# A change to a kernel

A Trainium2 kernel in Tile. Each change is traced through the code before it is run; then its result is given, and at the end why.

## The inputs

From the reference program:

~~~python
D_MODEL = 1024
BATCH = 1
SEQ = 512
DEPTH = 2
GRID_W = 64
CTX_LEN = 256
CONV_WIDTH = 512
CONV_TAPS = 3
HG_WIDTH = 512
HG_HEADS = 4
HG_HEAD_DIM = HG_WIDTH // HG_HEADS
MIX_WIDTH = CONV_WIDTH + HG_WIDTH
PROJ_WIDTH = 3 * CONV_WIDTH + 5 * HG_WIDTH
PROJ_SPLITS = (CONV_WIDTH, 2 * CONV_WIDTH, 3 * CONV_WIDTH, 3 * CONV_WIDTH + HG_WIDTH, 3 * CONV_WIDTH + 2 * HG_WIDTH, 3 * CONV_WIDTH + 3 * HG_WIDTH, 3 * CONV_WIDTH + 4 * HG_WIDTH)
CTX_STATE_LO = 3 * CONV_WIDTH + HG_WIDTH
CTX_STATE_HI = 3 * CONV_WIDTH + 4 * HG_WIDTH
CHUNK = 16
N_GROUPS = 4
EXPERTS_PER_GROUP = 8
N_EXPERTS = N_GROUPS * EXPERTS_PER_GROUP
TOP_K = 2
D_EXPERT = 512
ROUTE_BLOCK = 128
N_MOD = 6
NORM_EPS = 1e-6
kernel_name = 'hybrid_conv_hgrn2_hmoe_dit'
_first_inputs = setup_inputs
_narrow_inputs = setup_inputs
~~~

The reference program's inputs, by name, type and shape:

~~~text
x: float32 [1, 512, 1024]
c: float32 [1, 1024]
ctx: float32 [1, 256, 1024]
c_ctx: float32 [1024]
norm_w: float32 [2, 2, 1024]
w_ada: float32 [2, 1024, 6144]
b_ada: float32 [2, 6144]
w_in: float32 [2, 1024, 4096]
conv_w: float32 [2, 3, 512]
conv_norm_w: float32 [2, 512]
hg_lb: float32 [2, 2, 512]
hg_norm_w: float32 [2, 128]
w_out: float32 [2, 1024, 1024]
w_rg: float32 [2, 1024, 4]
b_rg: float32 [2, 4]
w_re: float32 [2, 1024, 32]
b_re: float32 [2, 32]
w_e_gu: float32 [2, 32, 1024, 1024]
w_e_down: float32 [2, 32, 512, 1024]
final_norm_w: float32 [1024]
~~~

## The kernel

This version passes the check below. Parts that the changes do not touch are left out, as marked.

~~~python
import math
from contextlib import ExitStack
import concourse.bass as bass
import concourse.tile as tile
from concourse import mybir
from concourse.bass import ds
from concourse._compat import with_exitstack
F32 = mybir.dt.float32
F32R = mybir.dt.float32r
I32 = mybir.dt.int32
BF = mybir.dt.bfloat16
AF = mybir.ActivationFunctionType
OP = mybir.AluOpType
AX = mybir.AxisListType.X
PSUM = bass.MemoryType.PSUM
DRAM = bass.MemoryType.DRAM
D = 1024
SEQ = 512
CTX = 256
TOK = SEQ + CTX
GRID = 64
EPS = 1e-6
NLT = SEQ // 128
NCT = CTX // 128
def vw(ap, off, dims):
    return bass.AP(tensor=ap.tensor, offset=ap.offset + off, ap=[list(ap.ap[0])] + [list(d) for d in dims])
class Backbone:
    def __init__(self, tc, io, out, dbg=None):
        self.tc, self.nc, self.io, self.out, self.dbg = tc, tc.nc, io, out, dbg or {}
    def setup(self, consts, tmp, ps, dram, stp):
        nc, io = self.nc, self.io
        self.modr = [dram.tile([2, 6 * D], F32, name=f"modr{l}") for l in range(2)]
        self.rows = rows = tmp.tile([128, 128], F32, name="rows")
        nc.gpsimd.memset(rows, 0.0)
        q = nc.sync
        def put(r, src):
            q.dma_start(rows[r:r + src.shape[0], :], src)
# ... lines 38 to 44 left out
        jp = tmp.tile([128, 128], I32, name="jp")
        nc.gpsimd.iota(jp, pattern=[[1, 128]], base=0, channel_multiplier=-1)
        self.ident = consts.tile([128, 128], F32, name="ident")
        nc.vector.tensor_scalar(self.ident, jp, 0.0, None, op0=OP.is_equal)
        self.ones1 = consts.tile([128, 1], F32, name="ones1")
        nc.vector.memset(self.ones1, 1.0)
        self.nhalf = consts.tile([128, 8], F32, name="nhalf")
        nc.vector.memset(self.nhalf, -0.5)
        pt = ps.tile([128, 512], F32, name="pS", bufs=2)
        nc.tensor.transpose(pt[:, :128], rows, self.ident)
        self.cols = cols = consts.tile([128, 128], F32, name="cols")
        nc.vector.tensor_copy(cols, pt[:, :128])
        sg = tmp.tile([128, 16], F32, name="sgc")
        nc.scalar.activation(sg, cols[:, :16], AF.Sigmoid)
        self.sT = stp.tile([128, 8, 32], F32, name="sT")
# ... lines 60 to 62 left out
        lb = tmp.tile([128, 8, 8], F32, name="lbt")
        lbo = consts.tile([128, 2, 8], F32, name="lbo")
# ... lines 65 to 79 left out
        io32 = tmp.tile([128, 2, 32], I32, name="io32")
# ... lines 81 to 83 left out
        self.mask = mask = consts.tile([128, 5, 32], I32, name="mask")
        xr = tmp.tile([128, 32], I32, name="xr")
        nc.vector.tensor_tensor(xr, io32[:, 0, :], io32[:, 1, :], op=OP.bitwise_xor)
        for h in range(5):
            t = tmp.tile([128, 2, 32], I32, name="mkt", bufs=2)
# ... lines 89 to 91 left out
    def setup_router(self, consts, tmp):
        nc = self.nc
        self.L = consts.tile([128, 6, 36], F32, name="L")
        self.G = consts.tile([128, 2, 6], F32, name="G")
        nb = max(self.ncols)
        self.idx64 = consts.tile([128, 2, nb], I32, name="idx64")
        self.idx32 = consts.tile([128, 2, nb], I32, name="idx32")
        self.idx128 = consts.tile([128, 3, 8], I32, name="idx128")
        self.idxs = consts.tile([128, 2, len(self.static[0])], I32, name="idxs")
        self.pf = consts.tile([128, 2, 2, 6], F32, name="pf")
        self.eid = consts.tile([1, 32], I32, name="eid")
        self.prefix = consts.tile([128, 33], F32, name="prefix")
        self.nov = consts.tile([1, 1], I32, name="nov")
        one = self.ident
        self.R2 = consts.tile([128, 36], F32, name="R2")
        nc.vector.tensor_add(self.R2, one[:, 0:36], one[:, 64:100])
        it = tmp.tile([128, 128], I32, name="it")
        nc.gpsimd.iota(it, pattern=[[1, 128]], base=0, channel_multiplier=0)
        self.io128 = consts.tile([128, 128], F32, name="io128")
        nc.vector.tensor_copy(self.io128, it)
        self.w8 = consts.tile([128, 8], F32, name="w8")
        nc.vector.tensor_scalar(self.w8, self.io128[:, :8], -1.0, 8.0, op0=OP.mult, op1=OP.add)
        self.val = consts.tile([128, 2, 6], F32, name="val")
        vi = tmp.tile([128, 2, 6], I32, name="vali")
# ... lines 116 to 120 left out
        self.onesb = consts.tile([128, 128], BF, name="onesb")
        nc.vector.memset(self.onesb, 1.0)
        jp = tmp.tile([128, 128], I32, name="jp2")
        nc.gpsimd.iota(jp, pattern=[[1, 128]], base=0, channel_multiplier=-1)
        self.tri = consts.tile([128, 128], BF, name="tri")
        nc.vector.tensor_scalar(self.tri, jp, 0.0, None, op0=OP.is_gt)
        hp = tmp.tile([128, 1], I32, name="hpi")
        nc.gpsimd.iota(hp, pattern=[[0, 1]], base=0, channel_multiplier=1)
        self.pcol = consts.tile([128, 1], F32, name="pcol")
        nc.vector.tensor_copy(self.pcol, hp)
        self.pcolb = consts.tile([128, 1], BF, name="pcolb")
        nc.vector.tensor_copy(self.pcolb, hp)
        self.off = {}
        for b, sh in ((64, 6), (32, 5)):
            t = tmp.tile([128, 1], I32, name=f"off{b}i")
            nc.vector.tensor_scalar(t, hp, sh, None, op0=OP.logical_shift_right)
            o = consts.tile([128, 2], F32, name=f"off{b}")
# ... lines 138 to 140 left out
        self.thr33 = consts.tile([32, 33], F32, name="thr33")
# ... lines 142 to 144 left out
        t = tmp.tile([32, 2], F32, name="thr")
# ... lines 146 to 149 left out
        self.io33 = consts.tile([32, 33], F32, name="io33")
# ... lines 151 to 153 left out
        for l in range(2):
            rooms = self.rooms[l]
            c = tmp.tile([32, 3], F32, name=f"rank{l}")
            t = tmp.tile([32, 2], F32, name="rankt", bufs=2)
# ... lines 158 to 172 left out
            b = consts.tile([32, 3], BF, name=f"rankb{l}")
            nc.vector.tensor_copy(b, c)
            self.rankb.append(b)
    def nwcol(self, l, i):
        return self.cols[:, 16 + 16 * l + 8 * i:24 + 16 * l + 8 * i]
    def ada_step(self, l, g, k, st, pool, ps, q, bufs):
        nc, io = self.nc, self.io
        if k == 0:
            st["ps"] = ps.tile([128, 512], F32, name="ada", bufs=1)
            row = st["row"] = pool.tile([128, 512], F32, name="adar", bufs=1)
# ... lines 183 to 186 left out
            if g == 2:
                nw = st["nw"] = pool.tile([64, 512], F32, name="adan", bufs=1)
# ... lines 189 to 191 left out
        w = pool.tile([128, 2048], F32, name="adaw", bufs=bufs)
        q.dma_start(w, io["w_ada"][l, 128 * k:128 * k + 128, 2048 * g:2048 * g + 2048])
        for j in range(4):
            nc.tensor.matmul(st["ps"][32 * j:32 * j + 32, :], self.sT[:, k, :], w[:, 512 * j:512 * j + 512],
                             start=k == 0, stop=k == 7)
        if k < 7:
            return
        row = st["row"]
        nc.vector.tensor_add(row, st["ps"], row)
# ... lines 201 to 205 left out
        if g == 0:
            pt = ps.tile([128, 512], F32, name="pS", bufs=2)
# ... lines 208 to 212 left out
    def ada_cols(self, l):
        nc = self.nc
        A = self.modA[l]
        nc.vector.tensor_scalar_add(A, self.modc[l][1], 1.0)
        nc.vector.tensor_mul(A, A, self.nwcol(l, 0).unsqueeze(2).to_broadcast([128, 8, 2]))
    def rstd(self, pool, ss, n, width, bufs=2):
        nc = self.nc
        r = pool.tile([128, 8], F32, name="rs", bufs=bufs)
        nc.vector.tensor_scalar(r[:, :n], ss, 1.0 / width, EPS, op0=OP.mult, op1=OP.add)
        nc.gpsimd.tensor_tensor(r[:, :n], r[:, :n], self.nhalf[:, :n], op=OP.pow)
        return r
    def square(self, x, pool):
        xn = pool.tile([128, D], F32, name="xn", bufs=2)
        ss = pool.tile([128, 1], F32, name="ss", bufs=2)
        self.nc.scalar.activation(xn, x, AF.Square, accum_out=ss)
        return xn, self.rstd(pool, ss, 1, D)
    def normalise(self, x, pool):
        xn, r = self.square(x, pool)
        self.nc.vector.tensor_scalar_mul(xn, x, r[:, :1])
        return xn
    def modulated(self, l, i, H, src, pool):
# ... lines 234 to 236 left out
        m = pool.tile([128, 8, 128], F32, name="mod", bufs=2)
        for k in range(8):
            A = self.modA[l][:, k, s:s + 1]
            B = self.modc[l][0][:, k, s:s + 1]
# ... lines 241 to 251 left out
    def norm_first(self, H, pool, ps):
        nc, io = self.nc, self.io
        XT = pool.tile([128, 8, TOK], F32, name="XT")
        for i in range(6):
            xt = pool.tile([128, D], F32, name="xin", bufs=2)
# ... lines 257 to 259 left out
            for h in range(2):
                pt = ps.tile([128, 512], F32, name="pS", bufs=2)
# ... lines 262 to 266 left out
    def norm_next(self, sq, x, pool, ps):
        nc = self.nc
        xn, r = sq
        nc.vector.tensor_scalar_mul(xn, x, r[:, :1])
        pt = [ps.tile([128, 512], F32, name="pS", bufs=2) for _ in range(2)]
        for k in range(8):
            nc.tensor.transpose(pt[k // 4][:, 128 * (k % 4):128 * (k % 4) + 128], xn[:, 128 * k:128 * k + 128], self.ident)
        return pt
    def split_w(self, src, pool, nat=False, eng=None):
        nc = self.nc
        shp = [2, 512] if nat else [8, 128]
        w = pool.tile([128] + shp, F32, name="raw", bufs=self.raw_bufs)
        nc.sync.dma_start(w, src.rearrange("(k p) f -> p k f", p=128))
        W = pool.tile([128, 2] + shp, F32R, name="hilo", bufs=self.hilo_bufs)
        nc.scalar.copy(W[:, 0], w)
        self.nsplit += 1
        eng = eng or (nc.vector if nat and self.nsplit % 2 else nc.gpsimd)
        eng.tensor_sub(W[:, 1], w, W[:, 0].bitcast(F32))
        return W
    def proj_T(self, W, H, ps, ctx=True):
        nc = self.nc
        for t in ((slice(0, 384), slice(384, 768)) if ctx else (slice(0, 512),)):
            pa = ps.tile([128, 512], F32, name="acc", bufs=3)
            o = pa[:, :t.stop - t.start]
            for k in range(8):
                for wi, hi in ((0, 0), (0, 1), (1, 0)):
                    nc.tensor.matmul(o, W[:, wi, k, :], H[k // 4][:, k % 4, hi, t], start=k == 0 and wi == hi,
                                     stop=k == 7 and wi == 1)
            yield o, t
    def proj_N(self, W, H, i, ps, group=range(4)):
        nc = self.nc
        pa = ps.tile([128, 512], F32, name="acc", bufs=3)
        t = slice(128 * i, 128 * i + 128)
        ks = [2 * u + a for u in group for a in range(2)]
        for k in ks:
            for hi, wi in ((0, 0), (0, 1), (1, 0)):
                nc.tensor.matmul(pa, H[k // 4][:, k % 4, hi, t], W[k // 2][:, wi, k % 2, :], start=k == ks[0] and wi == hi,
                                 stop=k == ks[-1] and hi == 1)
        return pa
    def gates(self, l, hd, pz, t, d, K2, Dk):
        nc = self.nc
        f, k = Dk[:, d, t], K2[:, d, t]
        nc.scalar.activation(f, pz, AF.Sigmoid)
        nc.scalar.activation(k, pz, AF.Sigmoid, scale=-1.0)
        if l == 1:
            c = 4 * d + hd
            nc.vector.tensor_scalar(f, f, self.om1[:, c:c + 1], self.lb1[:, c:c + 1], op0=OP.mult, op1=OP.add)
            nc.vector.tensor_scalar_mul(k, k, self.om1[:, c:c + 1])
    def query(self, l, pq, t, q, Q2, Dk, pool):
        nc = self.nc
        nc.scalar.activation(q[:, t], pq, AF.Sigmoid)
        nc.vector.tensor_mul(q[:, t], pq, q[:, t])
        for d in range(2):
            nc.vector.tensor_mul(Q2[:, 1 - d, t], Dk[:, d, t], q[:, t])
    def head(self, l, hd, K2, Q2, Dk, q, Vn, SG, pool, hg, ps):
        nc = self.nc
        last = l == 1
        TQ = SEQ if last else TOK
        nb = TQ // 128
        A = hg.tile([128, 4, 512], F32, name="Al", bufs=1)
        Ac = None if last else hg.tile([128, 2, 256], F32, name="Ac", bufs=1)
        Kv, Qv, Dv = K2[:], Q2[:], Dk[:]
        def half(t, width, t0, n, b):
            return vw(t, t0, [[2 * b, n // (2 * b)], [width + b, 2], [1, b]])
# ... lines 331 to 343 left out
        KS = pool.tile([128, TQ], F32, name="tmp", bufs=3)
        nc.vector.tensor_add(KS, K2[:, 0, :TQ], K2[:, 1, :TQ])
        red = hg.tile([128, nb, 32], F32, name="red", bufs=1)
        def merged(b):
            KM = pool.tile([128, TQ], F32, name="tmp", bufs=3)
            nc.scalar.copy(vw(KM[:], 0, [[2 * b, TQ // (2 * b)], [b, 2], [1, b]]), half(Kv, TOK, 0, TQ, b))
            return KM
        for lev in range(6):
            b = 2 ** (lev - 1) if lev else 0
            S = ps.tile([128, 512], F32, name="pS", bufs=2)
            KM = merged(b) if lev else KS
# ... lines 355 to 366 left out
        PA = ps.tile([128, 2, 512], F32, name="pA", bufs=1)
        KM = merged(32)
# ... lines 369 to 392 left out
        PA = ps.tile([128, 2, 512], F32, name="pA", bufs=1)
# ... lines 394 to 404 left out
        PA = ps.tile([128, 2, 512], F32, name="pA", bufs=1)
# ... lines 406 to 413 left out
        PT = ps.tile([128, 512], F32, name="pS", bufs=2)
# ... lines 415 to 418 left out
        KT = pool.tile([128, 512], F32, name="tmp", bufs=3)
        nc.scalar.copy(KT, PT)
        PT = ps.tile([128, 512], F32, name="pS", bufs=2)
# ... lines 422 to 425 left out
        S0 = pool.tile([128, 256], F32, name="tmp", bufs=3)
        nc.scalar.copy(S0, PT[:, :256])
        for lat in ((True,) if last else (True, False)):
            n = 4 if lat else 2
            PO = ps.tile([128, 512], F32, name="pS", bufs=2)
# ... lines 431 to 439 left out
            ss = pool.tile([128, 4], F32, name="ss4", bufs=2)
            jk = hg.tile([128, 128], F32, name="red", bufs=1)
# ... lines 442 to 448 left out
    def conv(self, l, cb, H, YC, CS, wcol, pool, wp, ps):
        nc = self.nc
        last = l == 1
        T = SEQ if last else TOK
        t = YC[:, cb, :T]
        W = self.split_w(wcol(4 + cb), wp)
# ... lines 455 to 458 left out
        W = self.split_w(wcol(8 + cb), wp)
        u = pool.tile([128, T], F32, name="tmp", bufs=3)
# ... lines 461 to 463 left out
        nc.scalar.activation(t, u, AF.Copy, scale=w[1])
        def add(o, i, j):
            nc.vector.scalar_tensor_tensor(o, i, w[j], o, op0=OP.mult, op1=OP.add)
# ... lines 467 to 477 left out
        W = self.split_w(wcol(cb), wp)
        sq = pool.tile([128, T], F32, name="tmp", bufs=3)
# ... lines 480 to 485 left out
    def squares(self, CS, ps):
        nc = self.nc
        sq, cb = self.sq
        n = sq.shape[1] // 128
        PO = ps.tile([128, 512], F32, name="pS", bufs=2)
        for i in range(n):
            nc.tensor.matmul(PO[:, i:i + 1], sq[:, 128 * i:128 * i + 128], self.ones1, start=True, stop=True)
        if cb == 0:
            nc.vector.tensor_copy(CS[:, :n], PO[:, :n])
        else:
            nc.vector.tensor_add(CS[:, :n], CS[:, :n], PO[:, :n])
    raw_bufs, hilo_bufs = 2, 4
    nsplit = 0
    def mixer(self, l, ps, st, ms):
        tc, nc, io = self.tc, self.nc, self.io
        last = l == 1
        nt = 4 if last else 6
        T = 128 * nt
        TQ = SEQ if last else TOK
        win = io["w_in"][l]
        def pool(name, side):
            return tc.tile_pool(name=f"{name}{l}", bufs=1, side=side, reuse_waits="tile")
        with pool("hy", "right") as hy, pool("wp", "right") as wp, pool("sg", "right") as sgp:
            HA = hy.tile([128, 4, 2, TOK], F32R, name="HA")
            YC = hy.tile([128, 4, TOK], F32, name="YC")
            HB = hy.tile([128, 4, 2, TOK], F32R, name="HB")
            H = [HA, HB]
            SG = sgp.tile([128, 6, 512], F32, name="SG")
            CS = sgp.tile([128, nt], F32, name="CS")
            vnp = pool("vn", "left")
            Vn = vnp.__enter__().tile([128, 6, 512], F32, name="Vn")
            wcol = lambda f: win[:, 128 * f:128 * f + 128]
            def nat(c, us=range(4), eng=None):
                return [self.split_w(win[256 * u:256 * u + 256, 512 * c:512 * c + 512], wp, True, eng) for u in us]
            def val(W, i):
                nc.scalar.copy(Vn[:, i, :], self.proj_N(W, H, i, ps))
            with pool("p0", "right") as p0:
                if l == 0:
                    XT = self.norm_first(H, p0, ps)
# ... lines 525 to 528 left out
                    W = nat(6)
# ... lines 530 to 532 left out
                else:
                    W = nat(6, range(2), nc.vector)
# ... lines 535 to 554 left out
            with pool("p1", "right") as p1:
# ... lines 556 to 561 left out
                def background(n):
                    for _ in range(n):
                        if ada:
                            self.ada_step(*ada.pop(0), ast, pa, ps, nc.scalar, 2)
                            if not ada:
                                self.ada_cols(1)
                def gate():
                    W = nat(7)
                    for i in range(nt):
                        pv = self.proj_N(W, H, i, ps)
                        g = SG[:, i, :]
                        nc.scalar.activation(g, pv, AF.Sigmoid)
                        nc.vector.tensor_mul(g, pv, g)
                        background(2)
                hs = {}
                def hproj(hd):
                    K2 = hg.tile([128, 2, TOK], F32, name="K2", bufs=2)
                    Q2 = hg.tile([128, 2, TQ], F32, name="Q2", bufs=2)
                    Dk = hg.tile([128, 2, TOK], F32, name="Dk", bufs=2)
                    q = hg.tile([128, TQ], F32, name="q", bufs=1)
                    for d in range(2):
                        W = self.split_w(wcol(16 + 4 * d + hd), wp)
# ... lines 584 to 586 left out
                    W = self.split_w(wcol(12 + hd), wp)
# ... lines 588 to 591 left out
                def chain(hd):
                    self.head(l, hd, *hs[hd], Vn, SG, p1, hg, ps)
                def cv(cb):
                    self.conv(l, cb, H, YC, CS, wcol, p1, wp, ps)
                    background(4)
# ... lines 597 to 610 left out
                if l == 0:
                    self.stp.__exit__(None, None, None)
                    xp = st.enter_context(tc.tile_pool(name="x", bufs=1, side="left", reuse_waits="tile"))
                    self.X = xp.tile([128, 6, D], F32, name="X")
# ... lines 615 to 626 left out
    def spread(self, t, out, ps):
        nc = self.nc
        n = t.shape[0]
        for h in range(0, n, 4):
            p = ps.tile([128, 512], F32, name="acc", bufs=3)
            for r in range(4):
                nc.tensor.matmul(p[:, 128 * r:128 * r + 128], self.ident[:n, h + r:h + r + 1].to_broadcast([n, 128]), t,
                                 start=True, stop=True)
            nc.scalar.copy(out[:, 128 * h:128 * h + 512], p)
    def modrow(self, l, s, m):
        return self.modr[l][s:s + 1, m * D:(m + 1) * D]
    def split_c(self, l, YC, Yc):
        nc = self.nc
        nt = 4 if l else 6
        n = 2
        for g0 in range(0, nt, n):
            sl = slice(128 * g0, 128 * (g0 + n))
            for cb in range(4):
                w = self.cols[:, 72 + 4 * l + cb:73 + 4 * l + cb]
                nc.scalar.activation(Yc[:, cb, 0, sl], YC[:, cb, sl], AF.Copy, scale=w)
                nc.vector.scalar_tensor_tensor(Yc[:, cb, 1, sl], YC[:, cb, sl], w, Yc[:, cb, 0, sl].bitcast(F32),
                                               op0=OP.mult, op1=OP.subtract)
    def split_h(self, l, SG, Yh, ps):
# ... lines 650 to 652 left out
        for g0 in range(0, nt, n):
            sl = slice(128 * g0, 128 * (g0 + n))
            w = self.cols[:, 96 + l:97 + l]
            for hd in range(4):
                pt = ps.tile([128, 512], F32, name="pS", bufs=2)
# ... lines 658 to 664 left out
    def proj_out(self, l, hy, sgp, SG, YC, CS, p2, wp, ps):
        nc, io = self.nc, self.io
        nt = 4 if l else 6
        def wo(g, h):
            return [self.split_w(io["w_out"][l, 256 * u:256 * u + 256, 512 * h:512 * h + 512], wp, True)
                    for u in (2 * g, 2 * g + 1)]
        W = [wo(0, 0), wo(0, 1)]
        wr = p2.tile([128, 8, 64], F32, name="wr")
# ... lines 673 to 675 left out
        br = p2.tile([128, 36], F32, name="br")
        nc.scalar.dma_start(br[:, 0:4], io["b_rg"][l:l + 1, :].to_broadcast([128, 4]))
        nc.scalar.dma_start(br[:, 4:36], io["b_re"][l:l + 1, :].to_broadcast([128, 32]))
        Yc = hy.tile([128, 4, 2, TOK], F32R, name="HA")
        self.split_c(l, YC, Yc)
        Yh = hy.tile([128, 4, 2, TOK], F32R, name="HB")
        self.split_h(l, SG, Yh, ps)
        Y = [Yc, Yh]
        r = p2.tile([128, 8], F32, name="rcv")
        nc.vector.tensor_scalar(r[:, :nt], CS, 1.0 / 512, EPS, op0=OP.mult, op1=OP.add)
        nc.gpsimd.tensor_tensor(r[:, :nt], r[:, :nt], self.nhalf[:, :nt], op=OP.pow)
        W3 = sgp.tile([128, 3, D], F32, name="SG")
        def bc(s, m, name, c=slice(0, D), bufs=1):
            t = p2.tile([128, c.stop - c.start], F32, name=name, bufs=bufs)
            nc.scalar.dma_start(t, self.modr[l][s:s + 1, m * D + c.start:m * D + c.stop].to_broadcast([128, c.stop - c.start]))
            return t
        def part(g, h, i, w, m2):
            p = self.proj_N([None] * (2 * g) + w, Y, i, ps, (2 * g, 2 * g + 1))
            if g:
                nc.vector.tensor_mul(p, p, m2)
            else:
                nc.vector.scalar_tensor_tensor(p, p, r[:, i:i + 1], m2, op0=OP.mult, op1=OP.mult)
            x = self.X[:, i, 512 * h:512 * h + 512]
            nc.vector.tensor_add(x, x, p)
# ... lines 700 to 710 left out
        w3 = hy.tile([128, 3, 2, D], F32, name="HA")
        w1 = hy.tile([128, 2, D], F32, name="YC")
        self.pre.append(self.load_chunks(32 * l + self.static[l][1], range(4), [w3[:, 0], w3[:, 1], w3[:, 2], w1]))
        hTs = [wp.tile([128, 8, 128], F32, name="raw", bufs=self.raw_bufs) for _ in range(2)]
        rows = {}
        for s, tiles in streams:
            m2 = bc(s, 2, "m2", slice(512, 1024), 2)
            ab = wp.tile([128, 2, D], F32, name="hilo", bufs=self.hilo_bufs)
# ... lines 719 to 722 left out
        def chain(i, rs):
# ... lines 724 to 729 left out
            for hh in range(2):
                pt = ps.tile([128, 512], F32, name="pS", bufs=2)
# ... lines 732 to 735 left out
            pl = ps.tile([128, 512], F32, name="pS", bufs=2)
# ... lines 737 to 741 left out
            pl = ps.tile([128, 512], F32, name="pS", bufs=2)
            nc.tensor.matmul(pl[:, :36], lt, self.R2, start=True, stop=True)
            nc.vector.tensor_add(self.L[:, i, :], pl[:, :36], br)
        junk = p2.tile([128, D], F32, name="junk")
        rss = {}
        for i in range(nt + 2):
            if i < nt:
                part(1, 1, i, W[0], rows[i][0])
                ss = p2.tile([128, 1], F32, name="ss", bufs=nt)
                nc.scalar.activation(junk, self.X[:, i, :], AF.Square, accum_out=ss)
                rss[i] = self.rstd(p2, ss, 1, D, nt)
            if i == nt + 1:
                w3 = hy.tile([128, 3, 2, D], F32, name="HB")
# ... lines 755 to 759 left out
    def route(self, l, pool, ps):
        nc = self.nc
        nt = 4 if l else 6
        L = self.L
        ti = iter(range(1000))
        def T(shape, dt=F32, p=128):
            return pool.tile([p] + shape, dt, name=f"r{next(ti)}")
        def tt(o, a, b, op):
            nc.vector.tensor_tensor(o, a, b, op=op)
            return o
        def ts(o, a, s1, s2, o0, o1=None):
            if o1 is None:
                nc.vector.tensor_scalar(o, a, s1, None, op0=o0)
            else:
                nc.vector.tensor_scalar(o, a, s1, s2, op0=o0, op1=o1)
            return o
        def bl(a, n):
            return a.unsqueeze(2).to_broadcast([128, a.shape[1], n])
        def first_max(x, n, m, o):
            tt(o, x, bl(m, n), OP.is_equal)
            tt(o, o, self.w8[:, 8 - n:].unsqueeze(1).to_broadcast([128, nt, n]), OP.mult)
            mx = T([nt])
            nc.vector.reduce_max(mx, o, axis=AX)
            return tt(o, o, bl(mx, n), OP.is_equal)
        def expo(x, n):
            sg = T([2, n])
            nc.scalar.activation(sg[:, 0, :], x, AF.Sigmoid)
            nc.scalar.activation(sg[:, 1, :], x, AF.Sigmoid, scale=-1.0)
            nc.vector.reciprocal(sg[:, 1, :], sg[:, 1, :])
            return tt(sg[:, 0, :], sg[:, 0, :], sg[:, 1, :], OP.mult)
# ... lines 790 to 798 left out
        AP_ = T([2, nt, 32])
        E = AP_[:, 0].rearrange("p t (i g) -> p t i g", g=4)
# ... lines 801 to 811 left out
        A = T([2, nt, 32])
# ... lines 813 to 815 left out
        C = tt(T([nt, 32], BF), A[:, 0], A[:, 1], OP.add)
        PA = ps.tile([128, 2, 512], F32, name="pA", bufs=1)
# ... lines 818 to 832 left out
        NB = self.ncols[l]
# ... lines 834 to 839 left out
        def onehot(o, slot):
            shp = [128, 2 * nt, o.shape[2]]
            return tt(o, self.io128[:, :shp[2]].unsqueeze(1).to_broadcast(shp),
                      slot.rearrange("p c t -> p (c t)").unsqueeze(2).to_broadcast(shp), OP.is_equal)
        def spread(tab, b, n):
            t = pool.tile([64, 2 * NB], F32, name="spr", bufs=2)[:b, :n]
            nc.vector.tensor_copy(t, tab[:b, :n])
            tab = ps.tile([128, 512], F32, name="pS", bufs=2)
            nc.tensor.matmul(tab[:, :n], rep[b], t, start=True, stop=True)
            return tab
        def values(ob, n, o):
            for v in range(2):
                for c in range(2):
                    tt(o[:, v, c], ob[:, c], bl(self.val[:, v, :nt], n), OP.mult)
            return o
        def table(os_, ob, ov, c0, n):
            b = os_.shape[2]
            tab = ps.tile([128, 512], F32, name="pS", bufs=2)
# ... lines 858 to 867 left out
        def index(tab, n, o, b, u, fl):
            f = 128.0 / b
            if l:
                ts(o[:, 0], tab[:, :n], f, self.off[b][:, 0:1], OP.mult, OP.add)
                ts(u, tab[:, :n], 1024.0, None, OP.add)
                return
            ts(fl, tab[:, :n], 512.0 - 1024.0, None, OP.is_ge)
            ts(o[:, 0], tab[:, :n], f, self.off[b][:, 0:1], OP.mult, OP.add)
            nc.vector.tensor_copy(u, tab[:, n:2 * n])
            nc.vector.scalar_tensor_tensor(u, tab[:, :n], 2.0, u, op0=OP.mult, op1=OP.add)
            ts(o[:, 1], u, f, self.off[b][:, 1:2], OP.mult, OP.add)
# ... lines 879 to 902 left out
        OHT = ts(T([32], BF, 32), rk[:32, 0:32], self.pcol[:32, :1], None, OP.is_equal)
        OH = ts(T([32], BF, 32), self.io128[:32, :32], rcol[:, :1], None, OP.is_equal)
# ... lines 905 to 916 left out
        of = T([1], p=32)
# ... lines 918 to 943 left out
        def gated(os_, ob, c0, n, o):
            b = os_.shape[2]
            tab = ps.tile([128, 512], F32, name="pS", bufs=2)
# ... lines 947 to 1009 left out
    def load_chunks(self, e, which, tiles, q=None):
        io = self.io
        wgu = io["w_e_gu"].rearrange("l e d f -> (l e) d f")
        wdn = io["w_e_down"].rearrange("l e d f -> (l e) d f")
        i = slice(e, e + 1) if isinstance(e, int) else ds(e, 1)
        for c, w in zip(which, tiles):
            src, r = (wgu, 256 * c) if c < 4 else (wdn, 256 * (c - 4))
            o = (q or self.nc.sync).dma_start(w, src[i, r:r + 256, :].rearrange("a (k p) f -> p (a k) f", p=128))
            if q is not None:
                self.tc.keep_in_program_order(o)
        return list(tiles)
    def ring(self, n=6):
        out = []
        for _ in range(n):
            pool, name = self.slots.pop(0)
            self.slots.append((pool, name))
            out.append(pool.tile([128, 2, D], F32, name=name))
        return out
    def load_expert(self, e, tiles):
        return self.load_chunks(e, range(6), tiles)
    def scatter(self, yb, idx, rows):
        nc = self.nc
        st = nc.gpsimd.indirect_dma_start(
            out=rows, out_offset=bass.IndirectOffsetOnAxis(ap=idx, axis=0), in_=yb, in_offset=None,
            bounds_check=rows.shape[0] - 1, oob_is_err=False)
        for o in self.scats:
            self.tc.declare_no_dep(st.ins, o.ins, reason="each row is written by one block")
        self.scats.append(st)
    def gather(self, xb, idx, rows):
        self.nc.gpsimd.indirect_dma_start(
            out=xb, out_offset=None, in_=rows, in_offset=bass.IndirectOffsetOnAxis(ap=idx, axis=0),
            bounds_check=rows.shape[0] - 1, oob_is_err=False)
    def rows_in(self, kind, idx, xb, pool, ps):
# ... lines 1043 to 1048 left out
        for a in range(0, w // 128, 4):
            n = min(4, w // 128)
            pt = ps.tile([128, 512], F32, name="pS", bufs=2)
            for j in range(n):
                nc.tensor.transpose(pt[:, 128 * j:128 * j + 128], xb[:, 128 * (a + j):128 * (a + j) + 128], self.ident)
            t = pool.tile([128, 4, 128], F32, name="xT", bufs=self.xT_bufs)
# ... lines 1055 to 1058 left out
    def gate_up(self, kind, xT, c, gu, pg):
        nc = self.nc
        f = 128 // kind
        for k in (2 * c, 2 * c + 1):
            st, sp = k == 0, k == 7
            if f == 1:
                for u in range(2):
                    nc.tensor.matmul(pg[u], xT[k], gu[:, k % 2, 512 * u:512 * u + 512], start=st, stop=sp)
            else:
                w = D // f
                for u in range(f):
                    nc.tensor.matmul(pg[kind * u:kind * u + kind, :w], xT[k], gu[:, k % 2, w * u:w * u + w],
                                     start=st, stop=sp)
    def activate(self, kind, pg, pool, ps):
        nc = self.nc
        hT = pool.tile([128, 4, 128], F32, name="hT", bufs=2)
        if kind == 128:
            h = pool.tile([128, 512], F32, name="au", bufs=2)
            nc.scalar.activation(h, pg[0], AF.Sigmoid)
            nc.vector.tensor_mul(h, pg[0], h)
            nc.vector.tensor_mul(h, pg[1], h)
            pt = ps.tile([128, 512], F32, name="pS", bufs=2)
            for j in range(4):
                nc.tensor.transpose(pt[:, 128 * j:128 * j + 128], h[:, 128 * j:128 * j + 128], self.ident)
            nc.scalar.copy(hT.rearrange("p a b -> p (a b)"), pt)
            return [hT[:, k, :] for k in range(4)]
        f = 128 // kind
        w = D // f
        au = pool.tile([128, 512], F32, name="au", bufs=2)
        nc.scalar.copy(au[:, :w], pg[:, :w])
        pt = ps.tile([128, 512], F32, name="pS", bufs=2)
        for j in range(w // 128):
            nc.tensor.transpose(pt[:, 128 * j:128 * j + 128], au[:, 128 * j:128 * j + 128], self.ident)
        pv = pt[:, :w].rearrange("p (j u s) -> p j u s", u=2, s=64)
        hT = vw(hT[:], 0, [[64, w // 128], [1, 64]])
        nc.scalar.activation(hT, pv[:, :, 0, :], AF.Sigmoid)
        nc.vector.tensor_mul(hT, pv[:, :, 0, :], hT)
        nc.vector.tensor_mul(hT, pv[:, :, 1, :], hT)
        if f == 2:
            return [hT[:, k, :] for k in range(4)]
        return [hT[:, k % 2, 32 * (k // 2):32 * (k // 2) + 32] for k in range(4)]
    def down(self, kind, hT, dn, idx, pool, ps):
        nc = self.nc
        f = 128 // kind
        w = D // f
        if len(idx) == 2:
            return self.down_here(kind, hT, dn, idx, pool, ps)
        idx, g0, g1 = idx
        def scale(pr, o, c):
            nc.scalar.activation(ms[pr, :o], self.m5s[pr, 1, c], AF.Copy, scale=g1[pr])
            nc.vector.scalar_tensor_tensor(ms[pr, :o], self.m5s[pr, 0, c], g0[pr], ms[pr, :o], op0=OP.mult, op1=OP.add)
        if f == 1:
            for h in range(2):
                c = slice(512 * h, 512 * h + 512)
                ms = pool.tile([128, 512], F32, name="au", bufs=2)
                scale(slice(0, 128), 512, c)
                py = ps.tile([128, 512], F32, name="acc", bufs=3)
                for k in range(4):
                    nc.tensor.matmul(py, hT[k], dn[k // 2][:, k % 2, c], start=k == 0, stop=k == 3)
                yb = pool.tile([128, 512], F32, name="ys", bufs=4)
                nc.vector.tensor_mul(yb, py, ms)
                self.scatter(yb, idx[h], self.yb.rearrange("t (f d) -> (t f) d", f=2))
            return
        ms = pool.tile([128, 512], F32, name="au", bufs=2)
        for u in range(f):
            scale(slice(kind * u, kind * u + kind), w, slice(w * u, w * u + w))
        yb = pool.tile([128, 512], F32, name="ys", bufs=4)
        py = ps.tile([128, 512], F32, name="acc", bufs=3)
        for k in range(4):
            for u in range(f):
                nc.tensor.matmul(py[kind * u:kind * u + kind, :w], hT[k], dn[k // 2][:, k % 2, w * u:w * u + w],
                                 start=k == 0, stop=k == 3)
        nc.vector.tensor_mul(yb[:, :w], py[:, :w], ms[:, :w])
        self.scatter(yb[:, :w], idx, self.yb.rearrange("t (f d) -> (t f) d", f=f))
    def down_here(self, kind, hT, dn, idx, pool, ps):
        nc = self.nc
        tok, gate = idx
        f = 128 // kind
        w = D // f
        grp = self.groups.setdefault(kind, [])
        e = len(grp)
        if not grp:
            self.YB.append(self.YB.pop(0))
            self.into[kind] = self.YB[-1]
        YB = self.into[kind]
        grp.append(tok)
        if len(grp) == f:
            self.tokens(kind, pool)
        if f == 1:
            for h in range(2):
                c = slice(512 * h, 512 * h + 512)
                py = ps.tile([128, 512], F32, name="acc", bufs=3)
                for k in range(4):
                    nc.tensor.matmul(py, hT[k], dn[k // 2][:, k % 2, c], start=k == 0, stop=k == 3)
                nc.vector.scalar_tensor_tensor(YB[:, c], py, gate, self.m5[:, c], op0=OP.mult, op1=OP.mult)
        else:
            py = ps.tile([128, 512], F32, name="acc", bufs=3)
            part = [(slice(kind * ((e - u) % f), kind * ((e - u) % f) + kind), slice(w * u, w * u + w)) for u in range(f)]
            for k in range(4):
                for pr, c in part:
                    nc.tensor.matmul(py[pr, :w], hT[k], dn[k // 2][:, k % 2, c], start=k == 0, stop=k == 3)
            for pr, c in part:
                nc.vector.scalar_tensor_tensor(YB[pr, c], py[pr, :w], gate[pr], self.m5[pr, c], op0=OP.mult, op1=OP.mult)
        if len(grp) == f:
            self.merge(kind, ps)
    def tokens(self, kind, pool):
# ... lines 1165 to 1167 left out
        tk = pool.tile([128, 4], F32, name="tk", bufs=2)
        if len(grp) < f:
            nc.vector.memset(tk, 4096.0)
        for g in range(f):
            pr = slice(kind * g, kind * g + kind)
            for u in range(f):
                e = (u + g) % f
                if e < len(grp):
                    nc.vector.tensor_copy(tk[pr, u:u + 1], grp[e][pr])
        for i in range(4):
            for u in range(f):
                nc.vector.tensor_scalar(self.OT[:, u, 128 * i:128 * i + 128], self.io128, 128.0 * i, tk[:, u:u + 1],
                                        op0=OP.add, op1=OP.is_equal)
    def merge(self, kind, ps):
        nc = self.nc
        f = 128 // kind
        w = D // f
        YB = self.into[kind]
        del self.groups[kind]
        n = min(w, 512)
        for i in range(4):
            if i % 2:
                pa = [ps.tile([128, 512], F32, name="acc", bufs=3) for _ in range(2)]
            else:
                t = ps.tile([128, 2, 512], F32, name="pA", bufs=1)
                pa = [t[:, 0, :], t[:, 1, :]]
            for c in range(0, D, n):
                nc.tensor.matmul(pa[c // 512][:, c % 512:c % 512 + n], self.OT[:, c // w, 128 * i:128 * i + 128],
                                 YB[:, c:c + n], start=True, stop=True)
            for h in range(2):
                x = self.X[:, i, 512 * h:512 * h + 512]
                nc.vector.tensor_add(x, pa[h], x)
    def begin(self, w, units, xp, ps):
        xT, pg = [], []
        for kind, ri, wi in units:
            xT.append(self.rows_in(kind, ri, self.rows_tile(kind), xp, ps))
        for j, (kind, ri, wi) in enumerate(units):
            if kind < 128:
                pg.append(ps.tile([128, 512], F32, name="acc", bufs=3))
            elif j == 0:
                p = ps.tile([128, 2, 512], F32, name="pA", bufs=1)
                pg.append([p[:, 0, :], p[:, 1, :]])
            else:
                pg.append([ps.tile([128, 512], F32, name="acc", bufs=3) for _ in range(2)])
        for c in range(4):
            for j, u in enumerate(units):
                self.gate_up(u[0], xT[j], c, w[c], pg[j])
        return w, units, pg
    def end(self, b, pool, ps):
        w, units, pg = b
        act = lambda j: self.activate(units[j][0], pg[j], pool, ps)
        hT = [act(0)]
        for j, (kind, ri, wi) in enumerate(units):
            if j + 1 < len(units):
                hT.append(act(j + 1))
            self.down(kind, hT[j], w[4:], wi, pool, ps)
    def rows_tile(self, kind):
        ts = self.xbs[0 if kind == 128 else 1]
        ts.append(ts.pop(0))
        return ts[-1]
    def units(self, l, r):
        out, f, n, p = [], self.col0[l][r], self.rooms[l][r], self.pair0[l][r]
        while n:
            kind = 128 if n >= 128 else 64 if n >= 64 else 32
            t, c = {128: (self.idx128, p), 64: (self.idx64, f), 32: (self.idx32, f)}[kind]
            g = getattr(self, f"gt{kind}")[:, :, c:c + 1]
            wi = t[:, 1, c:c + 1] if kind < 128 else [t[:, 1 + h, c:c + 1] for h in range(2)]
            wi = (getattr(self, f"tk{kind}")[:, c:c + 1], g[:, 0]) if l else (wi, g[:, 0], g[:, 1])
            out.append((kind, t[:, 0, c:c + 1], wi))
            n, f, p = n - kind, f + kind // 64, p + kind // 128
        return out
    def moe(self, l, stat, xp, mp, ps, ms2):
        tc, nc, io = self.tc, self.nc, self.io
        if l:
            self.m5 = mp.tile([128, D], F32, name="m5")
            self.spread(self.m5r, self.m5, ps)
            for i in range(2):
                self.YB.append(mp.tile([128, D], F32, name=f"YB{i}"))
                nc.gpsimd.memset(self.YB[-1], 0.0)
            self.OT = self.X[:, 4:6, :].rearrange("p a (b t) -> p (a b) t", b=2)
            self.groups, self.into = {}, {}
        for b in stat:
            self.end(b, mp, ps)
        left = [u[0] for r in self.order[l] for u in self.units(l, r)]
        def flush():
            for kind in list(self.groups):
                if kind not in left:
                    self.tokens(kind, mp)
                    self.merge(kind, ps)
        for n, r in enumerate(self.order[l]):
            e = nc.sync.value_load(self.eid[0:1, r:r + 1], min_val=32 * l, max_val=32 * l + 31)
            w = self.load_expert(e, self.ring())
            if n == 28:
                self.overflow(l, xp, mp, ps, ms2)
            self.end(self.begin(w, self.units(l, r), xp, ps), mp, ps)
            if l:
                for u in self.units(l, r):
                    left.remove(u[0])
                flush()
    def overflow(self, l, xp, mp, ps, ms2):
        tc, nc = self.tc, self.nc
        nt = 4 if l else 6
        NOV = self.NOV
        _, vals = nc.values_load_multi_w_load_instructions(self.nov[0:1, 0:1], min_val=0, max_val=NOV)
        ms2.__exit__(None, None, None)
        with tc.If(vals[0] > 0):
            cm = mp.tile([128, 33], F32, name="cm")
            nc.vector.tensor_scalar(cm[:, :32], self.prefix[:, 1:33], self.pcol[:, :1], None, op0=OP.is_le)
            nc.vector.reduce_sum(cm[:, 32:33], cm[:, :32], axis=AX)
            tp = ps.tile([128, 512], F32, name="pS", bufs=2)
            nc.tensor.transpose(tp[:1, :128], cm[:, 32:33], self.ident)
            ei = mp.tile([1, NOV], I32, name="ei")
            nc.vector.tensor_scalar(ei, tp[:1, :NOV], float(32 * l), None, op0=OP.add)
            tab = [ps.tile([128, 512], F32, name="acc", bufs=3) for _ in range(3)]
            nb = float(self.ncols[l])
            io = self.io128[:, :64].unsqueeze(1).to_broadcast([128, 2, 64])
            for c in range(2):
                for i in range(nt):
                    o = mp.tile([128, 512], F32, name="au", bufs=2)
                    nc.vector.tensor_scalar(o[:, :128].rearrange("p (f b) -> p f b", f=2), io,
                                            self.pf[:, 1, c, i:i + 1], None, op0=OP.is_equal)
                    ob, oT = o[:, 256:256 + NOV], o[:, 384:384 + NOV]
                    nc.vector.tensor_scalar(ob, self.io128[:, :NOV], nb, self.pf[:, 0, c, i:i + 1], op0=OP.add,
# ... lines 1291 to 1298 left out
            ti = mp.tile([128, 512], F32, name="au", bufs=2)
# ... lines 1300 to 1312 left out
            tp = ps.tile([128, 512], F32, name="pS", bufs=2)
            for c in range(4):
                nc.tensor.transpose(tp[:NOV, 128 * c:128 * c + 128], ti[:, NOV * c:NOV * c + NOV], self.ident)
            tx = (mp.tile([128, 512], F32, name="au", bufs=2) if l else mp.tile([128, 512], F32, name="ys", bufs=4))[:NOV]
# ... lines 1317 to 1319 left out
            with tc.For_i(0, vals[0], 1) as j:
                e = nc.sync.value_load(ei[0:1, ds(j, 1)], min_val=32 * l, max_val=32 * l + 31)
                w = self.load_expert(e, ring)
                xf = mp.tile([128, 4], F32, name="xf", bufs=1)
                with nc.allow_non_contiguous_dma(reason="one index per partition"):
                    nc.sync.dma_start(xf, self.xidx[ds(j, 1), :].rearrange("a (c p) -> p (a c)", p=128))
                ix = mp.tile([128, 2], I32, name="ix", bufs=1)
# ... lines 1327 to 1334 left out
    def combine(self, l, i, cp):
        nc = self.nc
        y = cp.tile([128, 2, D], F32, name="y", bufs=3)
        rows = self.ybs[l].rearrange("(t j) d -> t (j d)", j=2)[128 * i:128 * i + 128, :]
        n = 1 if i else 2
        for j in range(n):
            nc.sync.dma_start(y.rearrange("p a b -> p (a b)")[:, 2 * D // n * j:2 * D // n * (j + 1)],
                              rows[:, 2 * D // n * j:2 * D // n * (j + 1)])
        x = self.X[:, i, :]
        for j in range(2):
            nc.vector.tensor_add(x, x, y[:, j, :])
    def finish(self):
        tc, nc, io = self.tc, self.nc, self.io
        with tc.tile_pool(name="fin", bufs=1, side="right", reuse_waits="tile") as cp:
            fw = cp.tile([128, D], F32, name="fw")
            nc.sync.dma_start(fw, io["final_norm_w"].rearrange("(a d) -> a d", a=1).to_broadcast([128, D]))
            for i in range(4):
                x = self.X[:, i, :]
                o = cp.tile([128, D], F32, name="o", bufs=4)
                ss = cp.tile([128, 1], F32, name="ss", bufs=2)
# ... lines 1355 to 1358 left out
    def pool(self, name, l, side):
        return self.tc.tile_pool(name=f"{name}{l}", bufs=1, side=side, reuse_waits="tile")
    def dbgout(self, l, **k):
        for n, t in k.items():
            if f"{n}{l}" in self.dbg:
                a = t[:]
                if a.dtype == F32R:
                    a = a.bitcast(F32)
                self.nc.sync.dma_start(self.dbg[f"{n}{l}"], a)
# ... lines 1368 to 1372 left out
    NOV = 28
# ... lines 1374 to 1392 left out
    def run(self, stop=99):
        tc, nc = self.tc, self.nc
        self.plan()
        with ExitStack() as st:
            consts = st.enter_context(tc.tile_pool(name="consts", bufs=1, side="left"))
            ps = st.enter_context(tc.tile_pool(name="ps", bufs=1, space=PSUM))
            dram = st.enter_context(tc.tile_pool(name="dram", bufs=1, space=DRAM))
            self.modc = [[consts.tile([128, 8, 2], F32, name=f"mc{l}{m}") for m in range(2)] for l in range(2)]
            self.modA = [consts.tile([128, 8, 2], F32, name=f"mA{l}") for l in range(2)]
            self.stp = tc.tile_pool(name="st", bufs=1, side="left", reuse_waits="tile")
            stp = self.stp.__enter__()
            with tc.tile_pool(name="tmp", bufs=1, side="right", reuse_waits="tile") as tmp:
                self.setup(consts, tmp, ps, dram, stp)
            self.h2 = dram.tile([TOK, D], F32, name="h2")
            self.xidx = dram.tile([self.NOV, 512], F32, name="xidx")
            self.ybs = [dram.tile([256 * 6, D], F32, name="yb"), None]
            for l in range(2):
                with ExitStack() as ms:
# ... lines 1411 to 1413 left out
                    with ExitStack() as rs:
# ... lines 1415 to 1419 left out
                        ms2.__enter__()
                        r0, r1, r2, r3 = r
                        ra = self.slots
                        with self.pool("mx", l, "right") as xp:
                            self.scats = []
                            self.yb = self.ybs[l]
                            if l:
                                self.m5r = xp.tile([8, 128], F32, name="m5r")
# ... lines 1428 to 1430 left out
                            for n, k in (("64", nb), ("32", nb), ("128", 8), ("s", ns)):
                                setattr(self, "gt" + n, xp.tile([128, 2 - l, k], F32, name="gt" + n))
                                if l:
                                    setattr(self, "tk" + n, xp.tile([128, k], F32, name="tk" + n))
                            self.xbs = [[], [xp.tile([128, 512], F32, name=f"xb{i}") for i in range(3)]]
                            for t in self.xbs[1]:
                                nc.gpsimd.memset(t, 0.0)
                            with self.pool("rt", l, "right") as rp, self.pool("xq", l, "right") as xq:
                                e, chunk = 32 * l + self.static[l][2], [128, 2, D]
                                xw = xp.tile(chunk, F32, name="xw")
                                self.slots = r3
                                if l:
                                    wl = self.ring(1) + [xq.tile(chunk, F32, name="xq"), self.X[:, 4:6, :], xw] + self.ring(1)
                                else:
                                    wl = self.ring(1) + [xq.tile(chunk, F32, name="xq"), xw] + self.ring(2)
                                late = 5
                                self.pre[2] += self.load_chunks(e, range(1, late), wl[:late - 1])
                                if l:
                                    self.slots = r3[2:] + ra[:4] + r1 + r2 + r0[2:] + r3[:1] + ra[4:] + r0[:2] + r3[1:2]
                                else:
                                    self.slots = ra[:4] + r1 + r2 + r0[2:] + r3[:1] + ra[4:] + r0[:2] + r3[1:]
                                rt = self.route(l, rp, ps)
                                next(rt)
                                stat = []
                                for j, w in enumerate(self.pre):
                                    c = slice(j, j + 1)
                                    g = self.gts[:, :, c]
                                    wi = (self.tks[:, c], g[:, 0]) if l else (self.idxs[:, 1, c], g[:, 0], g[:, 1])
                                    stat.append(self.begin(w, [(32, self.idxs[:, 0, c], wi)], xp, ps))
                                    if j == 1:
                                        self.pre[2] += self.load_chunks(e, range(late, 6), wl[late - 1:], nc.gpsimd)
                                if l == 0:
                                    pool, name = self.slots.pop(0)
                                    self.m5s = pool.tile([128, 2, D], F32, name=name)
                                    for s in range(2):
                                        nc.sync.dma_start(self.m5s[:, s], self.modrow(l, s, 5).to_broadcast([128, D]))
                                xw = xp.tile(chunk, F32, name="xw")
# ... lines 1468 to 1479 left out
def kernel_body(ctx, tc, io, out):
    Backbone(tc, io, out).run()
_INS = ["x", "c", "ctx", "c_ctx", "norm_w", "w_ada", "b_ada", "w_in", "conv_w", "conv_norm_w", "hg_lb", "hg_norm_w",
        "w_out", "w_rg", "b_rg", "w_re", "b_re", "w_e_gu", "w_e_down", "final_norm_w"]
def kernel(**inputs):
# ... lines 1485 to 1491 left out
    for name in _INS:
        a = _np.ascontiguousarray(inputs[name])
        arrays[f"in_{name}"] = a
        io[name] = nc.dram_tensor(f"in_{name}", a.shape, _mybir.dt.from_np(a.dtype), kind="ExternalInput").ap()
    out = nc.dram_tensor("out", (1, SEQ, D), F32, kind="ExternalOutput").ap()
# ... lines 1497 to 1501 left out
~~~

## The check

Each version is built for the chip and then run in the instruction-level simulator with its race detector on. The run must end, and the outputs must be finite and agree with the reference within bounds. A version can fail by a data race, a semaphore race, a deadlock, NaN or inf, wrong values, a read of memory that it has not written, or a refusal by the build. The simulator fills memory that was never written with NaN and refuses most reads of bytes that still belong to an earlier tile. Tile gives a tile its slot at its first write; tiles of one tag take their slots in the order in which the code first writes them, while other ready work may be reordered; a deadlock over slots is found when the kernel is built. The race detector takes semaphore waits and drains, with what follows from them, as order. Queue order serves between TensorE's matmuls and transposes, except in the row-tile case below; on another engine it does not order a compute instruction's write after an earlier compute instruction's read, whatever the distance. It also counts as data races, when nothing orders them, two engines on one PSUM bank and 32-partition quadrant, reads included; two matmuls from different row tiles of one tiling mode into one bank and quadrant; and two Pool instructions in which different Q7 cores both read or both write the same 16 partitions, the cores being counted from each operand's start partition. A wait on an engine's compute instruction covers its earlier compute instructions. Most reads of SBUF or PSUM bytes last written under another tensor's name are refused, padding included.

## Change 1, to the kernel above

~~~diff
--- before.py
+++ after.py
@@ -1186,11 +1186,7 @@
         del self.groups[kind]
         n = min(w, 512)
         for i in range(4):
-            if i % 2:
-                pa = [ps.tile([128, 512], F32, name="acc", bufs=3) for _ in range(2)]
-            else:
-                t = ps.tile([128, 2, 512], F32, name="pA", bufs=1)
-                pa = [t[:, 0, :], t[:, 1, :]]
+            pa = self.pair(i, ps)
             for c in range(0, D, n):
                 nc.tensor.matmul(pa[c // 512][:, c % 512:c % 512 + n], self.OT[:, c // w, 128 * i:128 * i + 128],
                                  YB[:, c:c + n], start=True, stop=True)
@@ -1259,11 +1255,47 @@
             w = self.load_expert(e, self.ring())
             if n == 28:
                 self.overflow(l, xp, mp, ps, ms2)
+                if l:
+                    self.last_block(w, self.units(l, r)[0], xp, mp, ps)
+                    break
             self.end(self.begin(w, self.units(l, r), xp, ps), mp, ps)
             if l:
                 for u in self.units(l, r):
                     left.remove(u[0])
+                if n == 27:
+                    left.clear()
                 flush()
+    def last_block(self, w, unit, xp, mp, ps):
+        nc = self.nc
+        kind, idx, (tok, gate) = unit
+        assert kind == 32
+        t, o = self.YB[:2]
+        ms, yb = t[:, :256], t[:, 256:512]
+        b = self.begin(w, [unit], xp, ps)
+        part = [(slice(32 * u, 32 * u + 32), slice(256 * u, 256 * u + 256)) for u in range(4)]
+        for p, c in part:
+            nc.scalar.activation(ms[p], self.m5[p, c], AF.Copy, scale=gate[p])
+        for i in range(4):
+            nc.vector.tensor_scalar(o[:, 128 * i:128 * i + 128], self.io128, 128.0 * i, tok, op0=OP.add, op1=OP.is_equal)
+        hT = self.activate(kind, b[2][0], mp, ps)
+        py = ps.tile([128, 512], F32, name="acc", bufs=3)
+        for k in range(4):
+            for p, c in part:
+                nc.tensor.matmul(py[p, :256], hT[k], w[4 + k // 2][:, k % 2, c], start=k == 0, stop=k == 3)
+        nc.vector.tensor_mul(yb, py[:, :256], ms)
+        for i in range(4):
+            pa = self.pair(i, ps)
+            for u, (p, c) in enumerate(part):
+                nc.tensor.matmul(pa[u // 2][:, 256 * (u % 2):256 * (u % 2) + 256], o[p, 128 * i:128 * i + 128], yb[p],
+                                 start=True, stop=True)
+            for h in range(2):
+                x = self.X[:, i, 512 * h:512 * h + 512]
+                nc.vector.tensor_add(x, pa[h], x)
+    def pair(self, i, ps):
+        if i % 2:
+            return [ps.tile([128, 512], F32, name="acc", bufs=3) for _ in range(2)]
+        t = ps.tile([128, 2, 512], F32, name="pA", bufs=1)
+        return [t[:, 0, :], t[:, 1, :]]
     def overflow(self, l, xp, mp, ps, ms2):
         tc, nc = self.tc, self.nc
         nt = 4 if l else 6
@@ -1438,7 +1470,7 @@
                             with self.pool("rt", l, "right") as rp, self.pool("xq", l, "right") as xq:
                                 e, chunk = 32 * l + self.static[l][2], [128, 2, D]
                                 xw = xp.tile(chunk, F32, name="xw")
-                                self.slots = r3
+                                self.slots = list(r3)
                                 if l:
                                     wl = self.ring(1) + [xq.tile(chunk, F32, name="xq"), self.X[:, 4:6, :], xw] + self.ring(1)
                                 else:
~~~

### Trace

1. Diff, hunk by hunk.
 - `merge`: the choice of two PSUM tiles moves into `self.pair(i, ps)`; tags "acc" (bufs 3) and "pA" (bufs 1, two banks).
 - `moe`: at n == 28 with l == 1, `last_block` runs after `overflow`, then `break`. At n == 27, `left.clear()` runs before `flush()`.
 - `last_block`: reuses `self.YB[:2]` in SBUF ([128, 1024] F32 each), and touches tags "acc", "pA", the tags of `begin`/`activate`, and `self.X`.
 - `pair`: the helper.
 - `run`: `self.slots = list(r3)` in place of the alias.

2. `merge` through `pair`. For i = 0, 2 the old code made one "pA" tile and returned its two halves; `pair` does that. For i = 1, 3 it makes two "acc" tiles, as before. The first-write order of the tags is unchanged. This hunk is neutral.

3. `list(r3)`. `ring` pops slot 0 and appends it. With the alias, l == 1 rotated `r3` by two (`ring(1)` twice) and l == 0 by three. With the copy, `r3` stays put. Question: does a slot drop out or appear twice? For l == 1 the later list takes `r3[2:]`, `r3[:1]` and `r3[1:2]`, which partition `r3` in either rotation; for l == 0 it takes `r3[:1]` and `r3[1:]`, the same. Only the order of reuse shifts: at l == 1 the two slots used for `wl` come later than the rest of `r3`. The length of `r3` is in left-out lines of run. Each slot is still re-tiled through its pool, so waits follow from the tile releases. No fault shows.

4. Control flow at the end of layer 1. At n = 27, `left` becomes empty, so `flush` visits each key of `self.groups` and calls `tokens` then `merge`; `merge` deletes the group and iteration is over `list(...)`. For a partial kind-32 group, `tokens` memsets `tk` to 4096.0, so absent members give no one-hot match. The unfilled parts of YB were zeroed or hold older finite data, multiplied by zero. At n = 28 no group is open, so both YB tiles are free of pending results. Whether `self.order[1]` has exactly 29 entries and whether the last is one kind-32 unit rests on left-out lines; `assert kind == 32` would stop the build if the unit at n == 28 were of another kind. Three static experts (`self.static[l][0..2]` are used) leave 29 of 32, which agrees with n = 28 as the last trip. What overflow leaves in YB is not printed, but `last_block` overwrites what it reads.

5. SBUF writes before reads in `last_block`. `ms` is `t[:, :256]`: four activations write partitions 0-31, 32-63, 64-95, 96-127, 256 columns each, from `self.m5[p, c]` with `gate[p]`. `yb` is `t[:, 256:512]`, written whole by `tensor_mul(yb, py[:, :256], ms)`, one PSUM input and one SBUF input. `o[:, 0:512]` is written by four `tensor_scalar` calls. All stay under the YB tile names, so no bytes are read under another name. In `tensor_scalar`, `self.io128` is [128, 128] and `tok` is [128, 1]. These operands are legal.

6. Down matmuls into `py`. For k = 0..3 and u = 0..3 the output is `py[32u:32u+32, :256]`, with K = 128 and M = 32. These are different column tiles with disjoint quadrants and one accumulation group per quadrant, so `start` at k = 0 clears only that quadrant. They span all rows, so there is no row-tile conflict. This matches the form in `down_here`.

7. Values. `hT` is [128, 32] per k. Row 32u+s of `yb` holds columns 256u..256u+255 of slot s. `o[p, 128i:128i+128]` is the one-hot of slot s against tokens. `tokens` copies `grp[e][pr]` for any quarter, so `tok` is expected replicated per quarter. The product for u gives [128 tokens, 256] for output columns 256u, placed at `pa[u // 2][:, 256 * (u % 2):...]`. This is arithmetically right.

8. Hazards of those scatter matmuls. For i = 0, `pa` is the two halves of "pA", one bank each (512 F32 = 2048 bytes).
 - u = 0: lhsT `o[0:32, 0:128]`, rhs `yb[0:32]`, output `pa[0][:, 0:256]`. K = 32, start partition 0: row tile 0. M = 128: all four quadrants.
 - u = 1: lhsT `o[32:64, 0:128]`, rhs `yb[32:64]`, output `pa[0][:, 256:512]`. Row tile 32, same bank, all four quadrants.
 - u = 2 and 3: row tiles 64 and 96, both into `pa[1]`.
 Question: does anything order u = 0 against u = 1? Both are on TensorE with the same 32-row by 128-column mode, issued back to back, and no other engine stands between them. The operands `o` and `yb` are ready for both at once. Tile leaves two TensorE instructions with queue order only. The Trainium skill, under "PSUM — Partial Sum Buffer", states that different row tiles may not access one PSUM bank at the same time, that software must synchronise them, and that such writes into one bank × quadrant raise the collision error or give wrong sums. Disjoint columns do not help, since the conflict is per bank and quadrant. The check names this pair as a data race.

9. Does the passing code contain the same form? `merge` contracts over `self.OT[:, ...]`, K = 128, so there is one row tile only. `spread` uses K = n = 8 from partition 0 for every piece, again one row tile. The new block is the first printed place with K = 32 at partitions 0, 32, 64, 96 into a shared bank. It repeats for i = 1, 2, 3 on "acc" and "pA".

10. The `start=True` flags. u = 1 clears the bits u = 0 set in the same bank, but nothing accumulates afterwards, so the data would stand. The DVE adds read `pa[h]` after Tile's semaphore on the matmuls. PSUM reuse: `py` plus two "acc" tiles is three, within bufs 3, and each is released after its read, so no deadlock.

11. Weighing. The build appears to succeed as far as printed lines show, and the values are right arithmetically. The pairs u = 0/1 and u = 2/3 are unordered across row tiles in one bank on every schedule, and `last_block` is outside any `If`, so it always executes. The forecast is a PSUM data race; the residual doubt lies in the left-out lines and overflow.

Verdict before the run: it fails with a data race (chance of passing: 5 in 100).

### Result

The version failed with a data race.

~~~text
PsumBankConflict: PSUM bank conflict (core 0): PE WRITE(pA_16152) and the earlier PE WRITE(pA_16152) both use PSUM bank 6, partitions 0-31, and nothing orders them: the earlier instruction is PE instruction #9130 and engine PE is only synchronized with PE instructions through #9129. PSUM collision: two Tensor Engine matmuls from different row tiles (stationary operands at SBUF partitions 0 and 32, tiling mode 32x128) write the same PSUM bank quadrant (partitions 0-127 and 0-127) without ordering. The PE array runs different row tiles of one tiling mode concurrently; on trn2 this is NRT error 1004 (PSUM_COLLISION) at 4 or more fp32 columns per matmul and silently wrong sums at 1-2 columns.
Prior Instruction I-16153 :  PE Matmult wait:S[DVE_49]>=2282 out=[dt.float32@pA_16152_set:[[1024, 128], [1, 256]]] in=[dt.float32@YB1_12524_set+256:[[1024, 32], [1, 256]], dt.float32@xw_12289_set+1024:[[2048, 32], [1, 128]]] start_tensor_calc=True stop_tensor_calc=True tile_size=(32, 128) tile_position=(0, 0) 
Current Instruction I-16154 :  PE Matmult out=[dt.float32@pA_16152_set+256:[[1024, 128], [1, 256]]] in=[dt.float32@YB1_12524_set+33024:[[1024, 32], [1, 256]], dt.float32@xw_12289_set+66560:[[2048, 32], [1, 128]]] start_tensor_calc=True stop_tensor_calc=True tile_size=(32, 128) tile_position=(32, 0) 
~~~

## Trying a fix

Step 8 already found this. The message's I-16153 is its u = 0 matmul, tile_position (0, 0), and I-16154 its u = 1, tile_position (32, 0), 256 elements further into `pA_16152`: both land in bank 6. The repair has to give each row tile its own bank.

~~~diff
--- before.py
+++ after.py
@@ -1284,12 +1284,13 @@
                 nc.tensor.matmul(py[p, :256], hT[k], w[4 + k // 2][:, k % 2, c], start=k == 0, stop=k == 3)
         nc.vector.tensor_mul(yb, py[:, :256], ms)
-        for i in range(4):
-            pa = self.pair(i, ps)
+        for i in (0, 2):
+            pa = self.pair(0, ps) + self.pair(1, ps)
+            for a in range(2):
+                for u, (p, c) in enumerate(part):
+                    nc.tensor.matmul(pa[u][:, 256 * a:256 * a + 256],
+                                     o[p, 128 * (i + a):128 * (i + a) + 128], yb[p], start=True, stop=True)
             for u, (p, c) in enumerate(part):
-                nc.tensor.matmul(pa[u // 2][:, 256 * (u % 2):256 * (u % 2) + 256], o[p, 128 * i:128 * i + 128], yb[p],
-                                 start=True, stop=True)
-            for h in range(2):
-                x = self.X[:, i, 512 * h:512 * h + 512]
-                nc.vector.tensor_add(x, pa[h], x)
+                x = self.X[:, i:i + 2, c]
+                nc.vector.tensor_add(x, pa[u].rearrange("p (a b) -> p a b", a=2), x)
     def pair(self, i, ps):
         if i % 2:
~~~

Each of the four banks now receives one row tile only, filled by two token blocks of 256 columns. Reuse of a bank by another row tile waits for the vector adds that read it. Two banks of "pA" and two "acc" tiles per pass stay within the existing counts, and the columns still match `part`. What remains is the new three-dimensional add and a fault hidden behind the first, for example in the left-out set-up of `self.YB`; both look less likely than a pass. Chance of passing: 85 in 100.

The patched version passed the check.

The pass confirms the cure: within a pass each bank takes one row tile, and the vector adds order the second pass's reuse of the first's banks; the patched version was not run on a chip. No order is added inside a pass. Separate banks were one repair, not the only one as the try has it: real order between the row tiles would also have served. Each pass now takes both "pA" and two "acc" tiles, so the alternation of the two tags between token blocks is given up. The first scatter matmul of the second pass waits for the adds that read "pA" in the first, while the adds that read the "acc" tiles may still overlap it.

## Why change 1 failed

Different row tiles of one tiling mode need separate banks, or real order between them, wherever their output quadrants meet; disjoint columns do not help, and queue order does not serve. The check and the Trainium skill's page "PSUM — Partial Sum Buffer" both say so. Before the change every group went through `merge`, whose matmuls contract all 128 partitions of `self.OT`, so one row tile did all the writing. A chip would be harmed too: the skill reports measured error 1004 at 4 or more fp32 columns, and these matmuls write 256. The failing version was not run on a chip.

The trace in hindsight. The forecast was right. Step 8 decided it, and step 9 rightly set it apart from `merge` and `spread`.

Step 5 is false in "All stay under the YB tile names": the message shows the stationary operand in `xw_12289_set`, row step 2048, offset 1024, and only the moving operand in `YB1_12524_set`.

Step 4's "both YB tiles" is wrong for the same reason: `moe` appends two tiles, and `self.YB[:2]` reached one besides them, so the list holds at least three. Neither slip touches the cause.

Step 4's trip count and step 7's replicated `tok` rested on left-out lines. The failing run settled that the build succeeds, so that `assert kind == 32` holds, and that `last_block` is reached; it did not settle these two readings. The patched version keeps both the `break` and the use of `tok`, and its outputs agree with the reference within bounds, which supports both readings.

To carry over. When a full-height contraction is split into matmuls over 32-partition slices, list the stationary start partition and output bank of each. Where the output quadrants of different row tiles of one tiling mode meet, they need separate banks or real ordering between them, even when their columns are disjoint.
